# A change to a kernel

A Trainium2 kernel in Tile. Each change is traced through the code before it is run; then its result is given, and at the end why.

## The inputs

From the reference program:

~~~python
D_MODEL = 2048
BATCH = 1
SEQ = 512
DEPTH = 2
N_MIXERS = 2
N_ATTN_LAYERS = (DEPTH + 1) // 2
N_RWKV_LAYERS = DEPTH // 2
N_VRES_LAYERS = max(N_RWKV_LAYERS - 1, 0)
DA_HEAD_DIM = 128
DA_VALUE_DIM = 2 * DA_HEAD_DIM
DA_HEADS = D_MODEL // DA_VALUE_DIM
DA_WIDTH = DA_HEADS * DA_VALUE_DIM
DA_IN_COLS = 4 * DA_WIDTH
ROPE_THETA = 10000.0
Q_BLOCK = 128
RW_HEAD_DIM = 64
RW_HEADS = D_MODEL // RW_HEAD_DIM
RW_WIDTH = RW_HEADS * RW_HEAD_DIM
DECAY_RANK = max(32, int(round(1.8 * D_MODEL ** 0.5 / 32)) * 32)
ICLR_RANK = max(32, int(round(1.8 * D_MODEL ** 0.5 / 32)) * 32)
VRES_RANK = max(32, int(round(1.3 * D_MODEL ** 0.5 / 32)) * 32)
RW_IN_COLS = 4 * RW_WIDTH + DECAY_RANK + ICLR_RANK
RW_SPLITS = [RW_WIDTH, 2 * RW_WIDTH, 3 * RW_WIDTH, 4 * RW_WIDTH, 4 * RW_WIDTH + DECAY_RANK]
GN_EPS = 64e-5
NORM_EPS = 1e-6
kernel_name = "hybrid_diffattn_rwkv7_interleaved"
F32 = jnp.float32
~~~

The reference program's inputs, by name, type and shape:

~~~text
x: float32 [1, 512, 2048]
positions: int32 [1, 512]
norm_w: float32 [2, 2048]
da_w_in: float32 [1, 2048, 8192]
da_q_gain: float32 [1, 128]
da_k_gain: float32 [1, 128]
da_lam_q1: float32 [1, 128]
da_lam_k1: float32 [1, 128]
da_lam_q2: float32 [1, 128]
da_lam_k2: float32 [1, 128]
da_subln_w: float32 [1, 256]
da_w_out: float32 [1, 2048, 2048]
rw_w_in: float32 [1, 2048, 8384]
rw_mu: float32 [1, 8384]
rw_w0: float32 [1, 2048]
rw_decay_up: float32 [1, 96, 2048]
rw_a0: float32 [1, 2048]
rw_iclr_up: float32 [1, 96, 2048]
rw_k_k: float32 [1, 2048]
rw_k_a: float32 [1, 2048]
rw_r_k: float32 [1, 32, 64]
rw_gn_w: float32 [1, 2048]
rw_gn_b: float32 [1, 2048]
rw_w_out: float32 [1, 2048, 2048]
rw_vres_down: float32 [0, 2048, 64]
rw_vres_mu: float32 [0, 64]
rw_v0: float32 [0, 2048]
rw_vres_up: float32 [0, 64, 2048]
~~~

## The kernel

This version passes the check below. Parts that the changes do not touch are left out, as marked.

~~~python
import math
from contextlib import ExitStack
import numpy as np
import concourse.bacc as _bacc
import concourse.bass as bass
import concourse.tile as tile
from concourse import mybir
from concourse._compat import with_exitstack
from concourse.bass_utils import run_bass_kernel_spmd
from concourse.masks import make_identity
F32 = mybir.dt.float32
F32R = mybir.dt.float32r
# ... lines 13 to 19 left out
P = 128
D = 2048
T = 512
KT = D // P
NT = T // P
NH = 8
# ... lines 26 to 30 left out
AHEAD, SCAN, SOLVE = 2000, 5000, 4000
# ... lines 32 to 51 left out
def load_w(g, raw, block, k0, ks, queue=None):
    with g.tc.issue_after(g.last) if g.last and not queue else ExitStack():
        ld = (queue or g.nc.sync).dma_start(out=raw[:, ks, :], in_=block[:, k0 + ks.start : k0 + ks.stop, :])
    g.last = ld.ins if g.last and not queue else g.last
# ... lines 56 to 62 left out
def split_w(g, block, kg, cols, k0, raw=None):
    nc = g.nc
    held = raw is not None and block is not None
    if raw is None:
        raw = g.wraw.tile([P, kg, cols], F32, name="wraw", tag="wraw")
        load_w(g, raw, block, k0, slice(0, kg))
    n = kg // 2
    his, los = [], []
    for k in range(0, kg, n):
        hi = g.wh.tile([P, n, cols], F32R, name="wh", tag="wh")
        lo = g.wl.tile([P, n, cols], F32R, name="wl", tag="wl")
        with ExitStack() as after:
            if held and k0 + k < 4:
                for ins in g.made[k0 + k - 1] if k0 + k else [g.made_prm]:
                    after.enter_context(g.tc.issue_after(ins))
            nc.scalar.copy(hi[:], raw[:, k : k + n])
            g.split = nc.vector.tensor_sub(lo[:], raw[:, k : k + n], hi[:].bitcast(F32)).ins
        his.append(hi)
        los.append(lo)
    return Halves(his, n), Halves(los, n)
# ... lines 83 to 88 left out
class Chain:
    def __init__(self, g, steps, delay=0, at=0, rank=SCAN):
        self.steps, self.wait, self.at, self.rank = steps, delay, at, rank
        g.chains.append(self)
    def step(self, g):
        with g.tc.high_priority(offset=self.rank):
# ... lines 95 to 99 left out
        if self.wait is None:
            g.chains.remove(self)
    def finish(self, g):
        while self.wait is not None:
            with g.tc.issue_after(g.m.ins):
                self.step(g)
class Solve:
# ... lines 107 to 110 left out
    def step(self, g, m=None):
        g.at = m
        with g.tc.high_priority(offset=SOLVE):
            self.wait = next(self.steps, None)
        if self.wait is None:
            g.solve = None
    def finish(self, g):
        while self.wait is not None:
            self.step(g)
# ... lines 120 to 132 left out
def unit_tok(g, aH, aL, block, cols, npp=NT, more=None, late=True):
# ... lines 134 to 136 left out
    KG = 1024 // cols
    m = None
    for k0 in range(0, KT, KG):
        raw, fine = g.first.pop(0) if g.first else (None, False)
# ... lines 141 to 157 left out
    for r0, n, ap in pieces:
# ... lines 159 to 163 left out
    ps = g.ps.tile([P, 512], F32, name="prp", tag="pa", bufs=2)
# ... lines 165 to 198 left out
    for i, nm in enumerate(("da_q_gain", "da_k_gain")):
# ... lines 200 to 258 left out
        with g.tc.high_priority(offset=AHEAD):
# ... lines 260 to 294 left out
def attention(g, h, qkT, qkL, sq, vg, gap, rows=None, yT=None):
    nc, w = g.nc, g.work
    V, VL, G = vg.V, vg.VL, vg.G
    blocks = [Ctx() for _ in range(NT)]
    def scores(t):
        b, N = blocks[t], (t + 1) * P
# ... lines 301 to 304 left out
        for c in range(2):
# ... lines 306 to 314 left out
            nc.scalar.activation(p_[:, :N], s[:, :N], AF.Exp, bias=nb[:, c : c + 1],
                                 scale=sq[:, t, c : c + 1], accum_out=sm[:, c : c + 1])
# ... lines 317 to 323 left out
    def turn(t):
        b, N = blocks[t], (t + 1) * P
# ... lines 326 to 328 left out
        b.at = w.tile([P, 512], F32R, name="at", tag="at", bufs=1)
# ... lines 330 to 378 left out
    g.rowsplit = b.ins
    return hh, hl
class Feed:
    def __init__(self, g, src, n, home, ring=8, first=(6, 4)):
        self.g, self.src, self.n, self.home, self.ring, self.raw, self.rows = g, src, n, home, ring, [], []
        self.load(first[0])
        self.split(first[1])
    def load(self, upto):
        for k in range(len(self.raw), min(upto, self.n)):
            self.raw.append(self.home(k))
            self.g.nc.sync.dma_start(out=self.raw[k], in_=self.src[k * P : (k + 1) * P, :])
# ... lines 390 to 402 left out
        self.pairs, self.i = pairs, i
    def __getitem__(self, k):
        return self.pairs[k][self.i]
KP = 8
GROUPS = ((0, 2), (2, 2), (4, 2), (6, 2))
LOW = {"BKT": 2, "VS": 2, "AR": 3, "BK": 1, "LT": 1, "SX": 3}
QH, VH = 0, 1
class Seven:
# ... lines 411 to 427 left out
        with self.g.tc.high_priority(offset=0):
            self.form_sums(i)
    def form_sums(self, i):
        g, k0 = self.g, GROUPS[i][0]
# ... lines 432 to 450 left out
    def fetch(self, raw, k0, half, h, add=False):
        n = raw.shape[1]
        src = self.win[h, half, :, k0 : k0 + n, :]
# ... lines 454 to 460 left out
        return self.g.tc.high_priority(offset=AHEAD)
    def raw(self, n, k0, half, h):
        with self.ahead:
            raw = self.g.wraw.tile([P, n, 512], F32, name="wraw", tag="wraw")[:]
        self.fetch(raw, k0, half, h)
        return [raw]
# ... lines 467 to 469 left out
    def split(self, raws):
        g, out = self.g, []
        with self.ahead:
            for raw in raws:
                for k in range(raw.shape[1]):
                    hi = g.wh.tile([P, 512], F32R, name="wh", tag="wh")
                    lo = g.wl.tile([P, 512], F32R, name="wl", tag="wl")
                    g.nc.scalar.copy(hi[:], raw[:, k])
                    g.nc.vector.tensor_sub(lo[:], raw[:, k], hi[:].bitcast(F32))
                    out.append((hi, lo))
# ... lines 480 to 484 left out
    def product(self, out, lhs, raw, then=None, first=True, end=True):
        for k, n in GROUPS:
            raws = raw(k, n)
            for i, w in enumerate(self.split(raws)):
                for t in range(2):
                    mm3(self.g.nc, out[t][:], *lhs(k + i, t), w[0][:], w[1][:], first and k + i == 0,
                        end and k + i == KP - 1, self.g, True)
            if then:
                then(k, n, raws)
    def copy(self, out, ps):
        with self.g.tc.high_priority(offset=SCAN):
            for o, x in zip(out, ps):
                self.g.nc.scalar.copy(o[:], x[:])
    def take(self, out, x, y, op=ALU.add):
        with self.g.tc.high_priority(offset=SCAN):
            for o, a, b in zip(out, x, y):
                self.g.nc.vector.tensor_tensor(out=o[:], in0=a[:], in1=b[:], op=op)
    def queries(self, q, last):
# ... lines 503 to 506 left out
        with self.g.tc.high_priority(offset=SCAN):
            norm_qk(self.g, q)
        self.turning = Chain(self.g, keys(self.g, q, qkT, 9), 1, self.g.ticks + (42 if last else 34))
        return qkT
    def first_rows(self):
        g = self.g
        pairs = [g.low.tile([P, 2, T], F32, name="yr", tag=t, bufs=LOW[t]) for t in ("LT", "SX", "SX", "SX")]
        g.feed = Feed(g, g.yd, KT - 2, lambda k: pairs[k // 2][:, k % 2] if k < KP else g.spare(k), 6, (KP, 0))
    def head(self, h):
        g, A, B, U, W, T = self.g, self.A, self.B, self.U, self.W, self.T
        q, q01, q23, held = QK(g, 0), [], [], []
        def tile_of(k, n):
            return [T[:, k : k + n]]
        def grow(k0, half):
            def then(k, n, raws):
                self.fetch(T[:, k : k + n], k0 + k, half, h, True)
            return then
        def renew(k, n, raws):
            if h + 1 < NH:
                self.fetch(T[:, k : k + n], KP + k, QH, h + 1)
        def keep(k, n):
            if k + n < KP:
                held.append(self.raw(n, k, VH, h))
            else:
                q23.extend(q.more(2))
                held.append([x[:, None, :] for x in q23])
                for i, x in enumerate(held[-1]):
                    self.fetch(x, k + i, VH, h)
            return held[-1]
        def widen(k, n, raws):
            for i, x in enumerate(raws):
# ... lines 538 to 540 left out
        P3 = self.rows(KP, 0), lambda k, n: self.raw(n, KP + k, VH, h)
        P4 = self.form("S2"), tile_of, grow(KP, VH)
        P5 = self.rows(KP, 1), tile_of, renew
        P6 = self.form("S1"), lambda k, n: held[k // 2]
        P7 = self.form("S4"), tile_of, grow(0, QH)
        sub = ALU.subtract
        if h == 1:
# ... lines 548 to 550 left out
            self.copy(U, A)
            self.product(A, *P1)
            q01.extend(q.more(2))
            self.copy(q01, B)
            self.take(q01, q01, U, sub)
            self.product(B, *P4)
            self.copy(W, A)
            self.take(W, W, U)
            self.product(A, *P6)
            self.take(q01, q01, B, sub)
            self.take(W, W, B)
            A, B = B, A
        else:
            self.product(B, *P7)
            self.product(A, *P2, end=False)
            q01.extend(q.more(2))
            self.copy(q01, B)
            self.product(B, *P1)
            self.copy(U, A)
            if h == NH - 1:
                self.first_rows()
                P4 = P4[0], P4[1], lambda k, n, raws: [grow(KP, VH)(k, n, raws), g.feed.split(k + n)]
            self.product(A, *P4, first=False)
            self.copy(W, B)
            self.product(B, *P6)
            self.take(q01, q01, A, sub)
            self.take(W, W, A)
        self.product(A, *P5)
        self.take(q01, q01, B)
        self.take(q23, B, W, sub)
# ... lines 581 to 583 left out
        self.take(W, W, A)
        for c in [c for c in g.chains if c is not self.turning]:
            c.finish(g)
        vg = VG(g)
        self.take(U, U, B)
        with g.tc.high_priority(offset=AHEAD if h == NH - 1 else 0):
            for t, x in ((2, W[0]), (3, W[1]), (0, U[0]), (1, U[1])):
                vg.convert(g, t, x)
        self.A, self.B = B, A
        return qkT + (q.sq, vg)
NS = 6
KG = 2
FIRST = {0: 8, 1: 0}
PLAIN = (6, 14)
PLACES = {"11": (0, 0), "12": (0, 1), "21": (1, 0), "22": (1, 1)}
class Forms:
    def __init__(self, g, src, raws, homes):
        self.g, self.src, self.raws, self.homes = g, src, raws, homes
        self.at = {nm: [None] * len(homes) for nm in ("S1", "S2", "S3", "S4")}
# ... lines 603 to 609 stand in the diff
        for i, homes in enumerate(self.homes):
# ... lines 611 to 617 stand in the diff
                pool, t, m = tags[0]
                both = pool.tile([P, 2, n, 256], F32R, name="f" + nm, tag=t, bufs=m)
                at = [both[:, 0], both[:, 1]]
            else:
                at = [x[0].tile([P, n, 256], F32R, name="f" + nm, tag=x[1], bufs=x[2])[:] if type(x) is tuple else x
                      for x in tags]
            out = []
            for x in range(KG // n):
                hi, lo, v = at[2 * x], at[2 * x + 1], o[:, x * n : (x + 1) * n]
                nc.scalar.copy(hi, v)
                nc.vector.tensor_sub(lo, v, hi.bitcast(F32))
                out += [(hi[:, k], lo[:, k]) for k in range(n)]
            self.at[nm][i] = out
def add_w(g, raw, w, k0, c):
    g.nc.gpsimd.dma_start(out=raw, in_=w[c // 512, :, k0 : k0 + KG, :], accum_op=ALU.add)
class Blocks:
    def __init__(self, g, w, load, rows, sums, c0, x, acc, Ts, banks, done):
        self.g, self.w, self.load, self.rows, self.sums, self.banks, self.done = g, w, load, rows, sums, banks, done
        self.c1, self.c2, self.x, self.acc, self.Ts = c0, c0 + 512, x, acc, Ts
    def products(self, out, lhs, wt, first, end):
        for k in range(KG):
            for t in range(2):
                aH, aL = lhs(k, t)
                mm3(self.g.nc, out[t][:], aH, aL, wt[0][:, k, :], wt[1][:, k, :], first and k == 0,
                    end and k == KG - 1, self.g, True)
    def block(self, k0, t0):
        return lambda k, t: [x[:, t0 + t * P : t0 + (t + 1) * P] for x in self.rows[k0 + k]]
    def prod(self, out, i, form, raw, first=False, end=False):
        wt = split_w(self.g, None, KG, 512, 0, raw)
        if form in PLACES:
            t, kb = PLACES[form]
            lhs = self.block(FIRST[kb] + i * KG, t * 256)
        else:
            lhs = lambda k, t: [x[:, t * P : (t + 1) * P] for x in self.sums.at[form][i][k]]
        self.products(out, lhs, wt, first, end)
    def plain(self, k0, c, *outs):
# ... lines 654 to 667 stand in the diff
                self.g.nc.vector.tensor_tensor(out=a, in0=a, in1=b[:], op=op)
    def first11(self, i):
        if not i:
            self.X = self.banks(0)
        load_w(self.g, self.Ts[i], self.w[self.c1 // 512], FIRST[0] + i * KG, slice(0, KG))
        self.prod(self.X, i, "11", self.Ts[i], i == 0, i == NS // KG - 1)
        add_w(self.g, self.Ts[i], self.w, FIRST[0] + i * KG, self.c2)
        if i == NS // KG - 1:
            self.take("11", self.X)
    def first12(self, i, bank):
        if not i:
            self.y = self.banks(bank)
        if i < NS // KG:
# ... lines 681 to 719 stand in the diff
        self.done("22")
        self.take("21", X)
        z = self.banks(2)
        for i in range(N):
            if i == last and begin:
                begin(g.m)
# ... lines 726 to 742 stand in the diff
        one.first11(i)
# ... lines 744 to 750 stand in the diff
        two.first11(i)
    two.rest(begin)
def loader(g, w, homes):
    homes = list(homes)
    def load(k0, c):
        homes.append(homes.pop(0))
        pool, tag, bufs = homes[-1]
        raw = pool.tile([P, KG, 512], F32, name="wraw", tag=tag, bufs=bufs)
        load_w(g, raw, w[c // 512], k0, slice(0, KG))
        return raw
    return load
def flat(t):
    n = "abc"[: len(t.shape) - 1]
    n = " ".join(n)
    return t[:].rearrange(f"p {n} -> p ({n})").rearrange("p (k c) -> p k c", k=KG)
def layer0(g, aps):
    nc, tc = g.nc, g.tc
    lx = ExitStack()
    g.lc = lx.enter_context(tc.tile_pool(name="lc0", bufs=1))
    with ExitStack() as cx:
        tmpc = cx.enter_context(tc.tile_pool(name="tmpc", bufs=1))
# ... lines 772 to 775 left out
        def load_x(xt, cs, at):
            with tc.issue_after(g.last) if g.last else ExitStack():
                g.last = nc.sync.dma_start(
                    out=xt[:, :, at], in_=aps["x"][0, :, cs].rearrange("(t p) c -> p t c", p=P)).ins
        def load_first(k0, ks, queue=None):
            return load_w(g, g.first[k0 // 2][0], aps["da_w_in"][0, 0], k0, ks, queue)
        warm = g.ps.tile([P, 512], F32, name="warm", tag="pa", bufs=2)
        def warm_up(n, m=None):
            for _ in range(n):
                with tc.issue_after(m) if m else ExitStack():
                    m = nc.tensor.matmul(warm[:, :P], g.ident[:], g.ident[:], start=True, stop=True).ins
            return m
        with tc.high_priority(offset=AHEAD):
            xs += [xp.tile([P, NT, 512], F32, name=f"x{cb}") for cb in range(4)]
            g.first += [(g.wraw.tile([P, 2, 512], F32, name="wraw", tag="wraw"), i == 0) for i in range(3)]
# ... lines 791 to 795 left out
            on = g.const.tile([P, 1], F32, name="on")
            nc.vector.memset(on[:], 0.0)
            g.on = on
            with tc.issue_after(first):
                nc.scalar.copy(on[:], on[:])
# ... lines 801 to 809 left out
        g.last = None
        g.hH, g.hL, g.made = [], [], []
        def more(n, m):
            for k in range(len(g.hH), min(n, KT)):
                ps = g.ps.tile([P, 512], F32, name="xT", tag="pa", bufs=2)
                cb, c0 = k // 4, k % 4 * P
                for t in range(NT):
                    with tc.issue_after(m.ins if m else warmed):
                        last = nc.tensor.transpose(ps[:, t * P : (t + 1) * P], xs[cb][:, t, c0 : c0 + P], g.ident[:])
                if k == 0:
                    warm_up(7, last.ins)
                with tc.high_priority(offset=AHEAD):
                    g.made.append(make_h(g, ps, k))
        qk0 = unit_tok(g, g.hH, g.hL, aps["da_w_in"][0, 0], 512, more=more)
        sc = g.tmpc.tile([P, NT, 4], F32, name="ssc")
        for cb in range(4):
            for t in range(NT):
                junk = xp.tile([P, 512], F32, name="junkx", tag="junkx")
                with tc.issue_after(g.made[min(4 * cb + 4 + t, KT - 1)][0]):
                    nc.scalar.activation(junk[:], xs[cb][:, t, :], AF.Square, accum_out=sc[:, t, cb : cb + 1])
        nc.vector.reduce_sum(ss[:], sc[:], AX.X)
        nc.vector.tensor_scalar(ss[:], ss[:], 1.0 / D, EPS, ALU.mult, ALU.add)
# ... lines 832 to 835 left out
        with tc.issue_after(g.made[9][0]), tc.issue_after(g.made[9][1]):
# ... lines 837 to 840 left out
        with tc.issue_after(g.made[9][1]):
# ... lines 842 to 846 left out
    with ExitStack() as cx:
        g.work = cx.enter_context(tc.tile_pool(name="work", bufs=2))
# ... lines 849 to 853 left out
        for c in list(g.chains):
            c.finish(g)
        out = VG(g)
        with tc.high_priority(offset=AHEAD):
            for t in range(NT):
                out.convert(g, t, vg[t])
        before = qkT + (q.sq, out)
# ... lines 861 to 867 left out
        Tt = g.work.tile([P, KP, 512], F32, name="Tt", tag="T", bufs=1)
        g.spare = lambda k: Tt[:, (0, 1, 2, 3, 6, 7)[k % 6]]
        feed, rows = g.feed, g.feed.rows
        ch = Chain(g, attention(g, NH - 1, *before, 20, rows, Tt[:, 4:6]), 8)
        g.ssx = g.const.tile([P, NT, 4], F32, name="ssx")
        g.hH, g.hL, xs = [], [], []
        def new_x(cb):
# ... lines 875 to 877 left out
            elif cb == 2:
                xq = Tokens([w.tile([P, 512], F32, name="xq", tag="t1", bufs=4) for _ in range(NT)])
            else:
                both = [w.tile([P, 2, 512], F32, name="xq", tag=t, bufs=1) for t in ("VL", "V")]
                xq = Tokens([x[:, i] for x in both for i in range(2)])
            xs.append(xq)
        def store_x(cb, t):
            xr = xs[cb][:, t, :]
            junk = g.ps.tile([P, 512], F32, name="junkx", tag="pb")
            with tc.high_priority(offset=SCAN):
                nc.scalar.activation(junk[:], xr, AF.Square, accum_out=g.ssx[:, t, cb : cb + 1])
            nc.scalar.dma_start(out=g.xd[t * P : (t + 1) * P, cb * 512 : cb * 512 + 512], in_=xr)
        one = lambda *tags: [(g.const if t[:2] == "dd" else g.low if t in LOW else g.work, t, LOW.get(t, 1))
                             for t in tags]
        homes = ({"S1": one("dd0H", "dd0L"), "S2": one("BKT"), "S4": one("BKT"), "S3": one("VS")},
                 {"S1": one("VS"), "S2": one("AR"), "S4": one("AR"), "S3": one("G")},
                 {"S1": one("BK"), "S2": one("LT"), "S4": one("dd1H", "dd1L"), "S3": one("p0", "p1")})
        for cb in range(4):
            new_x(cb)
        sx = [g.low.tile([P, KG, 512], F32, name="frow", tag="SX", bufs=LOW["SX"])[:] for _ in range(3)]
        sums = Forms(g, g.yd, ((sx[0], sx[1]), (sx[2], Tt[:, 6:8]), (Tt[:, 0:2], Tt[:, 2:4])), homes)
        def acc_of(c0):
            return lambda nm: [xs[c0 + PLACES[nm][1]][:, 2 * PLACES[nm][0] + i, :] for i in range(2)]
        def done_of(c0):
            def done(nm):
                for i in range(2):
                    store_x(c0 + PLACES[nm][1], 2 * PLACES[nm][0] + i)
            return done
        def banks(i):
            if i < 2:
                return [g.pp.tile([P, 512], F32, name="pp", tag="pp") for _ in range(2)]
            return [g.ps.tile([P, 512], F32, name="z", tag="pa", bufs=2) for _ in range(2)]
        load = loader(g, aps["da_w_out"], ((g.wraw, "wraw", 3),))
        rs = g.work.tile([P, NT], F32, name="rs1", tag="al", bufs=1)
        ss = g.work.tile([P, NT], F32, name="ss1", tag="yT", bufs=1)
        def scale(cb, t):
            nc.vector.tensor_scalar(xs[cb][:, t, :], xs[cb][:, t, :], rs[:, t : t + 1], None, ALU.mult)
        def normalise(half):
            with tc.high_priority(offset=SOLVE):
                nc.vector.reduce_sum(ss[:, half], g.ssx[:, half], AX.X)
                nc.vector.tensor_scalar(ss[:, half], ss[:, half], 1.0 / D, EPS, ALU.mult, ALU.add)
                rsqrt(g, rs[:, half], ss[:, half], 2, "r4")
                if half.start == 0:
                    for t in range(2):
                        scale(0, t)
        def more_h(n, m):
            for k in range(len(g.hH), min(n, KT)):
                xq, c0 = xs[k // 4], k % 4 * P
                ps = g.ps.tile([P, 512], F32, name="xT", tag="pa", bufs=2)
                for t in range(NT):
                    if c0 == 0 and t >= 2:
                        scale(k // 4, t)
                    with tc.issue_after(m.ins) if m else ExitStack():
                        nc.tensor.transpose(ps[:, t * P : (t + 1) * P], xq[:, t, c0 : c0 + P], g.ident[:])
                with tc.high_priority(offset=AHEAD):
                    make_h(g, ps, KT + k)
        def half_h(k, half, m, bank=(g.ps, "pa", 2)):
            ps = bank[0].tile([P, 512], F32, name="xT", tag=bank[1], bufs=bank[2])
            for i in range(2):
                xq, c0 = xs[(k + i) // 4], (k + i) % 4 * P
                for t in range(2):
                    tt, at = 2 * half + t, (2 * i + t) * P
                    if c0 == 0 and half:
                        scale((k + i) // 4, tt)
                    with tc.issue_after(m.ins) if m else ExitStack():
                        nc.tensor.transpose(ps[:, at : at + P], xq[:, tt, c0 : c0 + P], g.ident[:])
            for i in range(2):
                with tc.high_priority(offset=AHEAD):
                    make_h(g, ps[:, 256 * i : 256 * i + 256], KT + k + i, k + i, half)
        def begin(m):
            normalise(slice(0, 2))
            for k in (0, 2):
                half_h(k, 0, m, (g.pp, "pp", 4))
            for cb in range(1, 4):
                for t in range(2):
                    scale(cb, t)
# ... lines 954 to 960 stand in the diff
        def products(k, wt, s, m):
            for c in range(2):
                wh, wl = [x[:, k % 4, c * RK : (c + 1) * RK] for x in wt]
                m = mm3(nc, pts[c][:RK, s], wh, wl, g.hH[k][:, s], g.hL[k][:, s],
                        k == 0 and s.start == 0, k == KT - 1, g, True)
            return m
        m, wts = g.m, []
        turns = [(k, half) for half in range(2) for k in range(0, KT // 2, 2)]
        for i, (k, half) in enumerate(turns):
            if 0 < i < len(turns) - 1:
# ... lines 971 to 973 left out
            if half == 0 and k % 4 == 0:
                wts.append(split_w(g, lora, 4, 2 * RK, k))
            for kk in (k, k + 1):
                m = products(kk, wts[kk // 4], slice(256 * half, 256 * half + 256), m)
        for k in range(KT // 2, KT):
            if k % 4 == 0:
                wts.append(split_w(g, lora, 4, 2 * RK, k))
# ... lines 981 to 983 left out
        for i in range(2):
# ... lines 985 to 987 left out
            g.dwda.append(split_act(g, m[:RK, :], g.const, f"dd{i}"))
    lx.close()
def make_h(g, ps, col, k=None, half=None):
    nc = g.nc
    if not half:
        g.hH.append(g.hp.tile([P, T], F32R, name="hH", tag="hH"))
        g.hL.append(g.hp.tile([P, T], F32R, name="hL", tag="hL"))
    s = slice(0, T) if half is None else slice(256 * half, 256 * half + 256)
    hh, hl = [x[-1 if k is None else k][:, s] for x in (g.hH, g.hL)]
    w = g.prm_a[:, col : col + 1]
    m = nc.scalar.activation(hh, ps[:], AF.Copy, scale=w)
    d = nc.vector.scalar_tensor_tensor(hl, ps[:], w, hh.bitcast(F32), ALU.mult, ALU.subtract)
    return m.ins, d.ins
def split_act(g, src, pool, tag):
    nc = g.nc
    hh = pool.tile(list(src.shape), F32R, name="sH" + tag, tag=tag + "H", bufs=1)
    hl = pool.tile(list(src.shape), F32R, name="sL" + tag, tag=tag + "L", bufs=1)
    nc.scalar.copy(hh[:], src)
    nc.vector.tensor_sub(hl[:], src, hh[:].bitcast(F32))
    return hh, hl
def unit_chan(g, block, cols, step=P, more=None, behind=(), pts=None):
    nc = g.nc
    n = cols // step
    pts = pts or [g.pp.tile([P, 512], F32, name="pp", tag="pp") for _ in range(n)]
    KG = 8 if cols == P else 4
    m = None
    for k0 in range(0, KT, KG):
        wh, wl = split_w(g, block, KG, cols, k0)
# ... lines 1016 to 1027 left out
def shift_mix(g, ps, rows, mu, omu, tag, bufs=2):
    nc, w = g.nc, g.work
    o_ = w.tile([P, T], F32, name="mix" + tag, tag=tag, bufs=bufs) if tag else g.ys.pop(0)
    nc.scalar.activation(o_[:rows, :], ps[:rows, :], AF.Copy, scale=omu)
    nc.vector.scalar_tensor_tensor(o_[:rows, 1:], ps[:rows, 0 : T - 1], mu, o_[:rows, 1:], ALU.mult, ALU.add)
    return o_
C = 64
NC_ = T // C
HALF = 32
# ... lines 1037 to 1040 left out
def rwkv_consts(g, aps):
# ... lines 1042 to 1045 left out
    pbs = [(16 * i, 16, r16(r)) for i, r in enumerate(rows)]
# ... lines 1047 to 1055 left out
    ps = g.ps.tile([P, 512], F32, name="pt", tag="pa", bufs=2)
# ... lines 1057 to 1061 left out
    nc.vector.tensor_scalar(g.omu[:], g.mu[:], -1.0, 1.0, ALU.mult, ALU.add)
    nc.vector.tensor_scalar(g.omut[:], g.mut[:], -1.0, 1.0, ALU.mult, ALU.add)
    g.prm = {}
    for nm, i, a, b in (("hw0", 0, 0.5, 0.0), ("ha0", 1, 0.5, 0.0), ("kk", 2, 1.0, 0.0), ("nkk", 2, -1.0, 0.0),
# ... lines 1066 to 1068 left out
        nc.vector.tensor_scalar(o[:], pb[:, 16 * i : 16 * i + 16], a, b, ALU.mult, ALU.add)
        g.prm[nm] = o
        yield 1
    for nm, first, second in (("bk_s0", "hkk", "hka"), ("bk_b0", "hkk", "omka"),
                              ("bk_s1", "hka", "hkk"), ("bk_b1", "omka", "hkk")):
# ... lines 1074 to 1078 left out
def rwkv_masks(g):
# ... lines 1080 to 1083 left out
    g.TT = [c.tile([P, NC_, 2, C], F32, name=f"TT{i}") for i in range(2)]
    for TT in g.TT:
        nc.gpsimd.memset(TT[:], 0.0)
# ... lines 1087 to 1103 left out
class Pair:
    done, now, scale = False, False, None
# ... lines 1106 to 1112 left out
def soon(g, pieces=None):
# ... lines 1114 to 1116 left out
def stage1(g, j, k, up):
# ... lines 1118 to 1120 left out
    ch = lambda ap: ap.rearrange("p (c t) -> p c t", c=NC_)
    th = []
    for i, nm in enumerate(("hw0", "ha0")):
        (uH, uL), (xH, xL) = up, g.dwda[i]
        ps = g.ps.tile([P, 512], F32, name="pt", tag="pb", bufs=2)
# ... lines 1126 to 1136 left out
    p.BK = g.low.tile([P, NC_, 2, C], F32, name="BK", tag="BK", bufs=1)
# ... lines 1138 to 1155 left out
    def scales():
        for i in range(2):
            nc.scalar.activation(p.BK[:, :, i, :], ch(tha[:]), AF.Identity, bias=col(f"bk_b{i}"),
                                 scale=col(f"bk_s{i}"))
# ... lines 1160 to 1178 left out
def gram(g, j, p):
    nc, w, BK = g.nc, g.work, p.BK
# ... lines 1181 to 1190 left out
    with g.tc.high_priority(offset=AHEAD):
# ... lines 1192 to 1209 left out
    ps = g.ps.tile([P, 512], F32, name="pt", tag="pb", bufs=2)
# ... lines 1211 to 1234 left out
    ps = g.ps.tile([P, 512], F32, name="pt", tag="pb", bufs=2)
# ... lines 1236 to 1243 left out
def t_solve(g, j, p):
# ... lines 1245 to 1247 left out
    LT = g.low.tile([P, HALF, HALF], F32, name="LT", tag="LT", bufs=1)
# ... lines 1249 to 1283 left out
def t_first(g, j, p):
    nc, w = g.nc, g.work
    p.solve.finish(g)
    p.X = w.tile([P, NC_, HALF], F32, name="X", tag="X", bufs=1)
    p.px = px = g.ps.tile([P, 512], F32, name="px", tag="pd", bufs=1)
    N = NC_ * HALF
# ... lines 1290 to 1293 left out
    for _, _, _, hi in BLOCKS:
        nc.scalar.copy(p.X[hi], px[hi, :N].rearrange("p (c s) -> p c s", c=NC_))
    for h, b0, _, _ in BLOCKS:
        r_ = slice(b0, b0 + C)
        nc.scalar.copy(p.G[r_, :, 0, h, :], p.AR[r_, :, 0, :])
def t_second(g, j, p):
    nc, TT, px = g.nc, g.TT[j % 2], p.px
    N = NC_ * HALF
# ... lines 1302 to 1305 left out
    for h, b0, lo, _ in BLOCKS:
# ... lines 1307 to 1311 left out
    ps = g.ps.tile([P, 512], F32, name="pt", tag="pd", bufs=1)
# ... lines 1313 to 1320 left out
    p.VS = g.low.tile([P, NC_, 2, C], F32, name="VS", tag="VS", bufs=2)
    ps = g.ps.tile([P, 512], F32, name="pt", tag="pd", bufs=1)
# ... lines 1323 to 1335 left out
def gated(g, j, p, gt, last=False):
# ... lines 1337 to 1352 left out
def scan_pair(g, j, p, gap, gap_s, others):
    nc, w, VS = g.nc, g.work, p.VS
    both = lambda ap: ap.rearrange("p h n -> p (h n)")
# ... lines 1356 to 1395 left out
    with g.tc.high_priority(offset=AHEAD):
# ... lines 1397 to 1402 left out
        for h, _ in HEADS:
# ... lines 1404 to 1409 left out
def centre(g, p):
# ... lines 1411 to 1413 left out
    for h in range(2):
        yg = Y[h][:, : NT * C].rearrange("p (t n) -> p t n", t=NT)
        nc.vector.reduce_sum(s1[:, :, h], yg, AX.X)
        nc.vector.tensor_scalar(s1[:, :, h], s1[:, :, h], 1.0 / C, None, ALU.mult)
        nc.vector.tensor_sub(p.yc[:, h::2, :], yg, s1[:, :, h : h + 1].to_broadcast([P, NT, C]))
def normal(g, p):
    nc, w, yc = g.nc, g.work, p.yc
    NG = 2 * NT
    sq = g.low.tile([P, NG, C], F32, name="ysq", tag="LT", bufs=1)
    nc.scalar.activation(sq[:], yc[:], AF.Square)
    var = g.small.tile([P, NG], F32, name="var", tag="var")
    nc.vector.reduce_sum(var[:], sq[:], AX.X)
    nc.vector.tensor_scalar(var[:], var[:], 1.0 / C, GN_EPS, ALU.mult, ALU.add)
    rs = g.small.tile([P, NG], F32, name="rsg", tag="rsg")
    rsqrt(g, rs[:], var[:], NG, "r8")
    def scale():
        nc.vector.tensor_mul(yc[:], yc[:], rs[:, :, None].to_broadcast([P, NG, C]))
    p.scale = scale
    if p.now:
        p.scale()
def finish_y(g, j, p):
    p.done = True
    nc, yc = g.nc, p.yc
    ps = g.ps.tile([P, 512], F32, name="pt", tag="pd", bufs=1)
# ... lines 1438 to 1440 left out
    nc.vector.scalar_tensor_tensor(p.y[:], ps[:], g.prm["hgw"][:, j : j + 1], p.y[:], ALU.mult, ALU.add)
def layer1(g, aps):
    nc, tc = g.nc, g.tc
    with ExitStack() as cx:
        g.lc = cx.enter_context(tc.tile_pool(name="lc1", bufs=1))
        g.work = cx.enter_context(tc.tile_pool(name="work1", bufs=2))
        rwkv_masks(g)
        w = g.work
        g.ys = [w.tile([P, T], F32, name="y", tag="y", bufs=4) for _ in range(4)]
        pairs = []
        def proj(i, j, **k):
            return unit_chan(g, aps["rw_w_in"][i, j], P, **k)[0]
        def begin(j, turns=()):
            c0 = j * P
            u = g.wraw.tile([RK, 2, P], F32, name="upw", tag="wraw")
# ... lines 1456 to 1458 left out
            pairs.append(stage1(g, j, shift_mix(g, proj(1, j, behind=turns), P, *mus(g, 1, j), "k", 1),
                                up))
        def receptances(j):
            def piece(f, i, p):
                def follow(m):
                    with tc.high_priority(offset=SCAN), tc.issue_after(m.ins):
                        f(g, i, p)
                return follow
            behind = [(39 if j == 1 else 39, lambda m: norms(g, j, pairs[j], m))]
            if j:
                behind += [(27 if j > 1 else 45, lambda m: [mask_gram(g, pairs[j - 1], h, m) for h in range(2)]),
                           (18 if j == 1 else 12, piece(t_first, j - 1, pairs[j - 1])),
                           (39 if j == 1 else 33, piece(t_second, j - 1, pairs[j - 1]))]
            return shift_mix(g, proj(0, j, behind=behind), P, *mus(g, 0, j), "r", 1)
        begin(0)
        r = receptances(0)
        for j in range(D // P):
            p = pairs[j]
            if j:
                others = [(1, lambda p=p: turn_keys(g, p, 0)), (2, lambda p=p: turn_keys(g, p, 4)),
                          (4, lambda p=p: turn_values(g, p))]
                if j > 1:
                    others.append((5 if j + 1 < D // P else 3, lambda i=j - 2: finish_y(g, i, pairs[i])))
                gaps = (6, 7) if j == 1 else (7, 8) if j < D // P - 1 else (5, 6)
                chain(g, j - 1, pairs[j - 1], 3 if j > 1 else 22, *gaps, others)
            ar = stage2(g, j, r, p)
            for q in pairs[j - 2 : j - 1] if j > 1 else ():
                q.now = True
                if q.scale:
                    with tc.issue_after(ar.ins):
                        q.scale()
            p.now = j + 2 >= D // P
            def behind(m, j=j, p=p):
                if j > 1:
                    pairs[j - 2].chain.finish(g)
                with tc.issue_after(m.ins):
# ... lines 1495 to 1497 left out
            if j + 1 == D // P:
                hooks.append((39, lambda m, p=p: [mask_gram(g, p, h, m) for h in range(2)]))
# ... lines 1500 to 1504 left out
            if j + 1 < D // P:
                begin(j + 1, turns)
            def finished(m, i=j - LAG):
                with tc.issue_after(m.ins):
                    gated(g, i, pairs[i], held)
                g.ys.extend((held, pairs[i].y))
            if j:
                gps = proj(3, j - 1, behind=[(36, finished)] if j >= LAG else ())
                held = gate(g, j - 1, gps, None)
# ... lines 1514 to 1516 left out
        gts = [held, gate(g, j, proj(3, j), "E")]
        feed = Feed(g, g.yd2, KT - 2, lambda k: w.tile([P, T], F32, name="yr", bufs=1, tag=(
            "r", "k", "th0", "th1", "l", "f", "xH", "xL")[k % 8])[:])
        rows = feed.rows
        def all_rows(n, m):
            feed(n, m)
            q = pairs[j - 1]
            if n >= 10 and not q.done:
                q.chain.finish(g)
                with tc.issue_after(m.ins):
                    finish_y(g, j - 1, q)
                    gated(g, j - 1, q, gts[0], True)
        def last_rows(m):
            rows.append(split_row(g, gts[0][:]))
            p.chain.finish(g)
            finish_y(g, j, p)
            gated(g, j, p, gts[1], True)
            rows.append(split_row(g, gts[1][:]))
        one = lambda *tags: [(g.low if t in LOW else w, t, {"y": 4}.get(t, LOW.get(t, 1))) for t in tags]
        homes = ({"S1": one("BKT"), "S2": one("BKT"), "S4": one("l", "f"), "S3": one("y", "y")},
                 {"S1": one("VS"), "S2": one("VS"), "S4": one("xH", "xL"), "S3": one("y", "y")},
                 {"S1": one("th0", "th1"), "S2": one("r", "k"), "S4": one("E", "thg"), "S3": one("yc", "v")})
        frow = [[g.low.tile([P, KG, 512], F32, name="frow", tag=t, bufs=1)[:] for t in ("LT", "BK")]]
        for _ in range(2):
            both = w.tile([P, 2, KG, 512], F32, name="frow", tag="G1", bufs=2)
            frow.append([both[:, i] for i in range(2)])
        sums = Forms(g, g.yd2, frow, homes)
        def sides(c0, early):
            acc = {}
            def acc_of(nm):
                if nm not in acc:
                    t = early if nm == "11" else "AR"
                    acc[nm] = g.low.tile([P, 2, 512], F32, name="acc", tag=t, bufs=3)
                return [acc[nm][:, i, :] for i in range(2)]
            def done(nm):
                t, c = PLACES[nm]
                for i, a in enumerate(acc_of(nm)):
                    r0, c1 = (2 * t + i) * P, c0 + 512 * c
                    nc.scalar.dma_start(out=aps["out"][r0 : r0 + P, c1 : c1 + 512], in_=a)
            return acc_of, done
        def banks(i):
# ... lines 1558 to 1570 stand in the diff
    g.nc, g.tc = nc, tc
    g.last, g.first, g.ticks = None, [], 0
    g.chains, g.later, g.soon, g.late, g.state, g.solve = [], [], [], [], None, None
    g.hp = ctx.enter_context(tc.tile_pool(name="hp", bufs=16))
    g.wh = ctx.enter_context(tc.tile_pool(name="whp", bufs=4))
    g.wl = ctx.enter_context(tc.tile_pool(name="wlp", bufs=4))
    g.low = ctx.enter_context(tc.tile_pool(name="low", bufs=1))
    g.const = ctx.enter_context(tc.tile_pool(name="const", bufs=1))
    g.wraw = ctx.enter_context(tc.tile_pool(name="wrawp", bufs=3))
    g.small = ctx.enter_context(tc.tile_pool(name="small", bufs=3))
    dr = ctx.enter_context(tc.tile_pool(name="dr", bufs=1, space=DRAM))
    g.yd = dr.tile([D, T], F32, name="yd")
    g.yd2 = dr.tile([D, T], F32, name="yd2")
# ... lines 1584 to 1587 left out
    for n, layer in ((4, layer0), (2, layer1)):
        with tc.tile_pool(name="pp", bufs=n, space=PSUM) as g.pp, \
                tc.tile_pool(name="ps", bufs=1, space=PSUM) as g.ps:
            layer(g, aps)
_INS = ["x", "positions", "norm_w", "da_w_in", "da_q_gain", "da_k_gain", "da_lam_q1", "da_lam_k1", "da_lam_q2",
        "da_lam_k2", "da_subln_w", "da_w_out", "rw_w_in", "rw_mu", "rw_w0", "rw_decay_up", "rw_a0", "rw_iclr_up",
        "rw_k_k", "rw_k_a", "rw_r_k", "rw_gn_w", "rw_gn_b", "rw_w_out"]
ORDERS = {1: (1, 0, 2), 2: (2, 1, 0, 3), 3: (2, 3, 1, 0, 4), 4: (4, 2, 1, 0, 3, 5)}
def kernel(**inputs):
    nc = _bacc.Bacc("TRN2", target_bir_lowering=False, num_devices=1, dynamic_dma_scratch_size=1024)
    arrays, aps = {}, {}
# ... lines 1599 to 1604 left out
    for n in ("da_w_out", "rw_w_out"):
# ... lines 1606 to 1610 left out
        aps[n] = nc.dram_tensor(f"in_{n}_dram", a.shape, mybir.dt.from_np(a.dtype), kind="ExternalInput").ap()
# ... lines 1612 to 1616 left out
~~~

## The check

Each version is built for the chip and then run in the instruction-level simulator with its race detector on. The run must end, and the outputs must be finite and agree with the reference within bounds. A version can fail by a data race, a semaphore race, a deadlock, NaN or inf, wrong values, a read of memory that it has not written, or a refusal by the build. The simulator fills memory that was never written with NaN and refuses most reads of bytes that still belong to an earlier tile. Tile gives a tile its slot at its first write; tiles of one tag take their slots in the order in which the code first writes them, while other ready work may be reordered; a deadlock over slots is found when the kernel is built.

## Change 1, to the kernel above

~~~diff
--- before.py
+++ after.py
@@ -603,7 +603,7 @@
     def load(self, i):
         for r, kb in zip(self.raws[i], (0, 1)):
             k0 = FIRST[kb] + i * KG
-            self.g.nc.gpsimd.dma_start(
+            self.g.nc.sync.dma_start(
                 out=r, in_=self.src[k0 * P : (k0 + KG) * P, :].rearrange("(k p) t -> p k t", p=P))
     def make(self, nm):
         nc = self.g.nc
@@ -611,7 +611,8 @@
             (a, b), (c, d) = [(r[:, :, 0:256], r[:, :, 256:512]) for r in self.raws[i]]
             o, x, y, op = {"S1": (d, b, d, ALU.subtract), "S2": (d, d, a, ALU.subtract),
                            "S4": (c, c, d, ALU.add), "S3": (b, a, b, ALU.subtract)}[nm]
-            nc.vector.tensor_tensor(out=o, in0=x, in1=y, op=op)
+            with self.g.tc.issue_after(self.g.rowsplit):
+                nc.vector.tensor_tensor(out=o, in0=x, in1=y, op=op)
             tags = homes[nm]
             n = KG if len(tags) < 2 * KG else 1
             if len(tags) == 1:
@@ -654,14 +655,12 @@
         wt = split_w(self.g, None, KG, 512, 0, self.load(k0, c))
         for out, t0, first, end in outs:
             self.products(out, self.block(k0, t0), wt, first, end)
-    def copy(self, nm, ps, sign=1.0):
-        nc, (t, c) = self.g.nc, PLACES[nm]
-        with self.g.tc.high_priority(offset=SCAN):
-            for i in range(2):
-                nc.scalar.activation(self.acc(nm)[i], ps[i][:], AF.Copy, scale=sign)
+    def want(self, *names):
+        for nm in names:
+            t, c = PLACES[nm]
+            for i, a in enumerate(self.acc(nm)):
                 r0 = (2 * t + i) * P
-                nc.gpsimd.dma_start(out=self.acc(nm)[i], accum_op=ALU.add,
-                                    in_=self.x[r0 : r0 + P, self.c1 + c * 512 : self.c2 + c * 512])
+                self.g.nc.sync.dma_start(out=a, in_=self.x[r0 : r0 + P, self.c1 + c * 512 : self.c2 + c * 512])
     def take(self, nm, ps, op=ALU.add):
         with self.g.tc.high_priority(offset=SCAN):
             for a, b in zip(self.acc(nm), ps):
@@ -681,39 +680,40 @@
             self.prod(self.y, i, "12", self.load(FIRST[1] + i * KG, self.c1), i == 0)
         else:
             self.plain(PLAIN[0], self.c1, (self.y, 0, False, True))
-            self.copy("11", self.y)
     def rest(self, begin=None, then=lambda nm: None):
         g, w, c1, c2, Ts, X = self.g, self.w, self.c1, self.c2, self.Ts, self.X
         N = NS // KG
         last = N - 1
         y, z = self.banks(1), self.banks(2)
         self.plain(PLAIN[0], c1, (z, 256, True, False))
+        self.want("21", "22")
         self.plain(PLAIN[1], c1, (y, 0, True, True), (z, 256, False, True))
         self.take("11", y)
         self.done("11")
-        self.copy("21", z)
+        self.take("21", z)
         then("S2")
         y, z = self.banks(1), self.banks(2)
         for i in range(N):
             self.prod(y, i, "S1", Ts[i], i == 0, i == last)
             add_w(g, Ts[i], w, FIRST[1] + i * KG, c2)
-        self.copy("22", y)
+        self.take("22", y)
         then("S4")
-        for n, k0 in enumerate(PLAIN):
-            self.plain(k0, c2, (z, 256, n == 0, n == 1), (y, 0, False, False))
-        self.take("22", z)
+        self.plain(PLAIN[0], c2, (z, 256, True, False), (y, 0, False, False))
+        self.want("12")
         for i in range(N):
             self.prod(X, i, "S2", Ts[i], end=i == last)
             add_w(g, Ts[i], w, FIRST[1] + i * KG, c1)
-        self.copy("12", X, -1.0)
+        self.take("12", X, ALU.subtract)
         then("S3")
         b22 = []
         for i in range(N):
             b22.append(self.load(FIRST[1] + i * KG, c2)[:])
-            self.prod(y, i, "S4", b22[i], end=i == last)
+            self.prod(y, i, "S4", b22[i])
             add_w(g, b22[i], w, FIRST[0] + i * KG, c2)
+        self.plain(PLAIN[1], c2, (z, 256, False, True), (y, 0, False, True))
         self.take("12", y)
         self.done("12")
+        self.take("22", z)
         for i in range(N):
             self.prod(X, i, "S3", b22[i], end=i == last)
         self.take("22", X, ALU.subtract)
@@ -726,17 +726,20 @@
             self.prod(z, i, "22", Ts[i], i == 0, i == last)
         self.take("21", z)
         self.done("21")
-def outputs_of(g, one, two, feed, finish, begin=None):
+def outputs_of(g, one, two, feed, finish, soon, begin=None):
     def pace(n):
         feed(4 + n // 2, g.m)
     N, s = NS // KG, 0
     for i in range(N + 1):
-        for x, (b, bank) in enumerate(((two, 0), (one, 1))):
+        for b, bank in ((one, 1), (two, 0)):
             pace(s)
+            if i == N - 1 and b is two:
+                b.want("11")
             b.first12(i, bank)
             s += KG
-        if i == 1:
+        if i == 1 and soon:
             one.sums.load(0)
+    two.take("11", two.y)
     for i in range(N):
         pace(s)
         pace(s + 1)
@@ -744,7 +747,12 @@
         s += KG
         if i:
             one.sums.load(i)
+        else:
+            one.want("11")
+            one.take("11", one.y)
     finish(g.m)
+    if not soon:
+        one.sums.load(0)
     one.sums.make("S1")
     one.rest(then=one.sums.make)
     for i in range(N):
@@ -954,7 +962,7 @@
         T2 = g.low.tile([P, KG, 512], F32, name="T2", tag="AR", bufs=LOW["AR"])[:]
         pairs = [Blocks(g, aps["da_w_out"], load, rows, sums, 512 * c, aps["x"][0], acc_of(c),
                         [flat(g.C), flat(g.S), T2], banks, done_of(c)) for c in (0, 2)]
-        outputs_of(g, *pairs, feed, lambda m: ch.finish(g), begin)
+        outputs_of(g, *pairs, feed, lambda m: ch.finish(g), True, begin)
         normalise(slice(2, 4))
         pts = [g.ps.tile([P, 512], F32, name="lora", tag=tag) for tag in ("pb", "pc")]
         lora = aps["rw_lora"]
@@ -1558,13 +1566,13 @@
             if i == 0:
                 return [g.pp.tile([P, 512], F32, name="pp", tag="pp") for _ in range(2)]
             return [g.ps.tile([P, 512], F32, name="pt", tag=("pb", "pc")[i - 1], bufs=2) for _ in range(2)]
-        Ts = [flat(x) for x in g.TT] + [g.low.tile([P, KG, 512], F32, name="T2", tag="SX", bufs=3)[:]]
+        Ts = [flat(g.TT[0]), g.low.tile([P, KG, 512], F32, name="T2", tag="SX", bufs=3)[:], flat(g.TT[1])]
         load = loader(g, aps["rw_w_out"], ((g.wraw, "wraw", 3),))
         two = []
         for c0 in (0, 1024):
             acc_of, done = sides(c0, "SX")
             two.append(Blocks(g, aps["rw_w_out"], load, rows, sums, c0, g.xd, acc_of, Ts, banks, done))
-        outputs_of(g, *two, all_rows, last_rows)
+        outputs_of(g, *two, all_rows, last_rows, False)
 @with_exitstack
 def body(ctx, tc, nc, aps):
     g = Ctx()
~~~

### Trace

Step 1. The hunks, in order.
- `Forms.load`: the `yd`/`yd2` reads move from `gpsimd` to `sync`. Destinations are the `raws` (SX slots and `Tt` in layer 0; LT, BK, G1 in layer 1).
- `Forms.make`: the `tensor_tensor` now sits inside `issue_after(g.rowsplit)`.
- `Blocks.copy` (PSUM to acc, then accumulating DMA of x) becomes `want` (a plain DMA of x into acc), with `take` used afterwards.
- `first12`: the closing `copy("11")` is dropped.
- `rest`: `want` calls are added and copies become takes. `plain(PLAIN[1], c2, ...)` and `take("22", z)` move behind the S4 loop.
- `outputs_of`: order becomes one, two. Adds `want("11")`, `take("11")` and a `soon` switch for `sums.load(0)`.
- Call sites pass `soon`. Layer 1's `Ts` becomes TT[0], the SX tile, TT[1].

Step 2. `Forms.load` on `sync`. It is a plain fp32 copy with no cast and no accumulate, so the sync queue may carry it. `yd` and `yd2` are tiles of the pool `dr`, so Tile tracks the store-to-load dependency. Rows reached are FIRST 8 + 4 + 2 = 14 blocks at most, inside the 16. Legal.

Step 3. Does `g.rowsplit` exist before the first `make`? It is set by `g.rowsplit = b.ins`, just above `return hh, hl`; the head of that function is left out. The return shape matches the pairs that `split_row` yields, and such splitting precedes the first `make`, since `finish(g.m)` runs before `one.sums.make("S1")`. The edge is NoSync and only orders one engine's queue behind an earlier instruction. Nothing printed contradicts it.

Step 4. Is the sum still the same with `want` and `take`? For "12" the old code wrote -X and then added x; the new code loads x and then does `take("12", X, ALU.subtract)`. For "21" and "22", x is loaded by `want("21", "22")` before `take("21", z)` and `take("22", y)`. For "11", `want` precedes `take("11", one.y)`, which precedes the X take in `first11` at i = 2. RAW edges on acc are tracked. Each accumulator is written before it is read, and the values agree.

Step 5. PSUM in layer 0. `pp` has 4 slots. `one.y` takes two and `two.y` two in the first loop. `two.take("11", two.y)` is traced before `one.first11(0)` asks for X, so two slots come free. `one.take("11", one.y)` follows at i = 0, before `rest` asks for `banks(1)`. X then keeps two slots and y the other two. z uses the two "pa" slots; the second z now lives until `take("22", z)`, still before the next `z = self.banks(2)`. This fits.

Step 6. Accumulation flags. y gets S1 with first at i = 0, then PLAIN[0], S4 and PLAIN[1], all with first false. z gets PLAIN[0] with first true and PLAIN[1] with first false. The Trainium skill's PSUM page says that a matmul without `first_mm` adds where the bit is set and that `last_mm` has no effect, so moving the end flag to PLAIN[1] changes no value.

Step 7. The moved `plain` and the raw weight slots. The lines in the new order are:
`b22.append(self.load(FIRST[1] + i * KG, c2)[:])` with `self.prod(y, i, "S4", b22[i])` and `add_w(...)`, for i = 0, 1, 2;
`self.plain(PLAIN[1], c2, (z, 256, False, True), (y, 0, False, True))`;
`self.prod(X, i, "S3", b22[i], end=i == last)`, for i = 0, 1, 2.
N = NS // KG = 6 // 2 = 3. In layer 0 `load` is `loader(g, aps["da_w_out"], ((g.wraw, "wraw", 3),))`: one home, tag "wraw", 3 slots. Layer 1 is built the same way. `homes.append(homes.pop(0))` merely rotates a list of one.

By hand: i = 0 takes the first slot for b22[0], i = 1 the second, i = 2 the third. Each tile is read for S4, updated by `add_w`, and read again for S3, so its release depends on the S3 read. After the loop all three slots are held.

Then `plain` runs `split_w(self.g, None, KG, 512, 0, self.load(k0, c))`, which asks for a fourth "wraw" tile. Its first write, the DMA, has to wait until some b22 tile is released.

Step 8. Could the scheduler let S3's split run first and so free b22[0]? S3's `split_w` reads b22[0] in `nc.scalar.copy(hi[:], raw[:, k : k + n])`, where hi is a new "wh" tile, and in `tensor_sub` into a "wl" tile. `plain` also creates two "wh" and two "wl" tiles, earlier in the code. Tiles of one tag are first written in code order, so S3's "wh" tile cannot be first written before the one of `plain`.

The cycle is then: the raw DMA of `plain` waits for the release of b22[0]; that release waits for the S3 split; the S3 split's "wh" tile comes after the "wh" tile of `plain`; that tile's copy reads the raw of `plain`, which the DMA has not filled. Priority cannot break it, because none of these edges is a priority.

Step 9. Is there a way out in the printed lines? b22 needs three tiles at once, since S3 runs after all of S4. No other home is given to `loader`. The "wraw" pool is `tile_pool(name="wrawp", bufs=3)`, and the load passes `bufs=3`. In the version before, both PLAIN loads came before the first b22 load, and their raws were released once split, so three slots sufficed. The two other moved loads cause nothing of the kind: `plain(PLAIN[0], c2, ...)` still precedes b22, and S3 reuses b22 without loading.

Step 10. Remaining places. Layer 1's SX slots hold T2 and the two "11" accumulators: three tiles for three slots in the printed closing stage. AR carries "21", "22", "12" of `one`, then those of `two` as the stores of `one` release them. Moving `sums.load(0)` after `finish` in layer 1 makes LT and BK be taken later, with the data read only by `make`. The swap in `Ts` keeps three 4 KiB buffers indexed alike by both blocks. Earlier holders of some tags lie in left-out lines; none of this is needed for the finding.

Step 11. Weighing. The slot cycle of steps 7 and 8 is certain on every schedule, arises at the first `one.rest` in layer 0, and is found as a slot deadlock while the kernel is built. No race or wrong value can be reached before it. The forecast is a deadlock over the "wraw" slots.

Verdict before the run: it deadlocks (chance of passing: 4 in 100).

### Result

The version deadlocked.

~~~text
DeadlockException: Deadlock detected!
Tile wraw_9206 (needed by I-9207, InstDMACopy from kernel.py::54) is waiting for a slot of tag 'wraw' (without tag= or offset=, a tile's tag is its name) of pool 'wrawp' (bufs=3); all of that tag's slots are held by wraw_9137, wraw_9160, wraw_9183.
Tile VS_10830 (needed by I-11148, InstMemset from kernel.py::1366) is waiting for a slot of tag 'VS' (without tag= or offset=, a tile's tag is its name) of pool 'low' (bufs=2); all of that tag's slots are held by fS1_8848, fS3_9125.
If the tiles on a line above must be live at the same time, raise bufs= for their tag or give some of them another tag.
  line 1621, in kernel: with tile.TileContext(nc) as tc:
~~~

## Trying a fix

Steps 7 and 8 found this fault. In the message `wraw_9206` is the fourth tile, the raw of the moved `plain(PLAIN[1], c2, ...)`; `wraw_9137`, `wraw_9160` and `wraw_9183` are b22, filling bufs=3. `VS_10830` waits behind it: `fS3_9125` needs the S3 products, which never run.

~~~diff
--- before.py
+++ after.py
@@ -708,8 +708,9 @@
         b22 = []
         for i in range(N):
+            if i == last:
+                self.plain(PLAIN[1], c2, (z, 256, False, True), (y, 0, False, False))
             b22.append(self.load(FIRST[1] + i * KG, c2)[:])
-            self.prod(y, i, "S4", b22[i])
+            self.prod(y, i, "S4", b22[i], end=i == last)
             add_w(g, b22[i], w, FIRST[0] + i * KG, c2)
-        self.plain(PLAIN[1], c2, (z, 256, False, True), (y, 0, False, True))
         self.take("12", y)
         self.done("12")
~~~

With two b22 tiles held, PLAIN[1] takes the third slot and frees it at its split, which waits on no S3 work; b22[2] follows. Three slots suffice in both layers. Both banks receive the same products, and y now ends with the last S4. The main risk is a second fault in layer 1, whose SX, AR and G1 slots the stopped build may not have reached, and whose earlier holders are partly left out. Passing is likely. Chance of passing: 85 in 100.

The patched version passed the check.

The pass confirms that three "wraw" slots suffice once PLAIN[1] asks before the last `b22` load, and that no second fault shows in layer 1; not run on a chip. The patch cures the fault. It gives up part of the move: one S4 round now follows PLAIN[1], and the load of `b22[2]` waits for that split. The run tested all hunks together, so none is proven alone.

## Why change 1 failed

The deciding rule is Tile's: tiles of one tag are first written in code order, and a slot goes to a later tile only when an earlier one is released. So no priority can bring S3's splits ahead of the split of `plain`. In the first kernel both PLAIN loads at c2 preceded the `b22` loads, and their raws were released at the split, before all three slots were held.

On a chip. The build stops while the instructions are being ordered, so no program exists and nothing reaches a chip.

The trace in hindsight. The forecast of the trace was right, and steps 7 and 8 decided it. Step 11's place, the first `one.rest` in layer 0, fits too: `one.rest(then=one.sums.make)` alone makes the S3 form, and "VS" is next wanted by a memset beyond it.

Step 9 is false in "The two other moved loads": of the weight loads inside `rest` only PLAIN[1]'s at c2 moved; PLAIN[0] stays ahead of `b22`, and S3 loads nothing. The conclusion stands.

The trace did not foresee the waiting "VS" tile. Step 3 rests on a guess about a left-out function head, and step 10 partly on left-out holders of tags. The failing build could not settle the values in steps 4 and 6. The patched version passed with the same terms in each bank, though y takes PLAIN[1] before its last S4 and ends there.

To carry over. When a load is moved, count the earlier tiles of its tag that are still held at the new place against `bufs`. If they fill it, at least one of them must be releasable without waiting for the new tile, whether through data or through a tile of another tag that comes later in code order.
